# A change to a kernel

A Trainium2 kernel in Tile. Each change is traced through the code before it is run; then its result is given, and at the end why.

## The inputs

From the reference program:

~~~python
D_MODEL = 1024
BATCH = 1
SEQ = 512
DEPTH = 2
N_MIXERS = 2
N_SUBLAYERS = 3
ATTN_HEADS = 8
ATTN_HEAD_DIM = D_MODEL // (2 * ATTN_HEADS)
ATTN_V_DIM = 2 * ATTN_HEAD_DIM
Q_BLOCK = 128
NUM_BUCKETS = 32
MAX_DISTANCE = 128
HGRN_EXPAND = 128
HGRN_HEADS = D_MODEL // HGRN_EXPAND
HGRN_FORGET_DIM = HGRN_HEADS * HGRN_EXPAND
HGRN_HEAD_V = D_MODEL // HGRN_HEADS
HGRN_CHUNK = 64
D_FF = 2816
N_ATTN_LAYERS = (DEPTH + 1) // 2
N_HGRN_LAYERS = DEPTH // 2
EPS = 1e-6
DEPTH_2 = 1
GLA_HEADS = 4
GLA_DK = 48
GLA_DV = 96
GLA_GATE_RANK = 16
GLA_GATE_NORM = 16.0
GLA_CHUNK = 64
DSA_HEADS = 6
DSA_DH = 64
IDX_HEADS = 4
IDX_DIM = 32
TOPK_MAX = 256
QUERY_BLOCK = 128
POOL_GROUPS = 4
POOL_GC = 64
POOL_WINDOWS = (2, 4, 8, 16)
REL_BUCKETS = 32
REL_MAX_DIST = 128
GLA_W = GLA_HEADS * GLA_DV
DSA_W = DSA_HEADS * DSA_DH
POOL_W = POOL_GROUPS * POOL_GC
D_MIX = GLA_W + DSA_W + POOL_W
IN_COLS = sum(IN_SIZES)
_drawn_inputs = setup_inputs
def setup_inputs(seed=0):
    out = dict(first_inputs(seed))
    for name, value in second_inputs(seed + 1).items():
        if name != "x":
            out[name + "_2"] = value
    return out
def setup_inputs(seed=0):
    import zlib
    import numpy as np
    out = dict(_drawn_inputs(seed))
    spreads = {}
    factors = {'norm_g': 4.046,
     'attn_q_gain': 8.0,
     'attn_k_gain': 8.0,
     'attn_subln_gain': 8.0,
     'hgrn_out_gain': 25.08,
     'gla_gate_b_2': 18.137,
     'gla_norm_g_2': 22.685,
     'rel_bias_2': 64.0,
     'pool_scale_2': 18.654,
     'norm_g_2': 3.616,
     'gla_gate_w2_2': 3.954}
    for name, (base, spread) in spreads.items():
        noise = np.random.default_rng([zlib.crc32(name.encode()), seed]).standard_normal(out[name].shape)
        drawn = base * np.exp(spread * noise) if base else spread * noise
        out[name] = jnp.asarray(drawn.astype(out[name].dtype))
    for name, factor in factors.items():
        out[name] = (out[name] * factor).astype(out[name].dtype)
    return out
~~~

## The kernel

This version passes the check below. Parts that the changes do not touch are left out, as marked.

~~~python
import math
import numpy as np
import concourse.bass as bass
import concourse.tile as tile
from concourse import mybir
F32 = mybir.dt.float32
F32R = mybir.dt.float32r
I32 = mybir.dt.int32
AF = mybir.ActivationFunctionType
ALU = mybir.AluOpType
AX = mybir.AxisListType
PSUM = bass.MemoryType.PSUM
D = 1024
# ... lines 14 to 17 left out
EPS = 1e-6
NSUB = 6
def bf(t):
    return t.bitcast(F32)
class Stream:
# ... lines 23 to 29 stand in the diff
                    self.steps.append((None, self.ada, i, j))
                self.steps.append((None, self.done, i))
                continue
            for u in range(2):
                K = src.shape[3 - 1]
                n = len(self.halves)
                for a, b in pieces or [(0, K // 2), (K // 2, K)]:
                    self.steps.append((n, self.split, i, u, a, b))
                self.halves.append((key, u))
            self.steps.append((None, self.done, i))
        self.steps.reverse()
        for _ in range(raws):
            self.dma_one()
    def dma_one(self):
# ... lines 44 to 47 left out
        key, src, pieces = self.items[i]
        shape = src.shape[1:]
        n = math.prod(shape)
        t = self.k.p_raw.tile([128, 2048], F32, tag="raw", name="raw")
        if len(shape) == 2:
            v = t[:, :n].rearrange("p (a b) -> p a b", a=shape[0])
            self.k.nc.sync.dma_start(out=v, in_=src)
        else:
            v = t[:, :n].rearrange("p (a b c) -> p a b c", a=shape[0], b=shape[1])
            for p, q in pieces or [(0, shape[1])]:
                self.k.nc.sync.dma_start(out=v[:, :, p:q], in_=src[:, :, p:q])
        self.raw[i] = v
    def done(self, i):
        del self.raw[i]
# ... lines 62 to 64 left out
    def ada(self, i, j):
        self.k.ada_dot(self.items[i][0], self.raw[i], j)
    def split(self, i, u, a, b):
        k = self.k
        K, c = self.items[i][1].shape[2:]
        if self.late(i):
            c0 = self.items[i][0][2] * 4 + u * 2
            self.parts[self.n_made] = k.hh[:, c0:c0 + 2], k.hl[:, c0:c0 + 2]
        elif a == 0:
            hi = k.p_hi.tile([128, 1024], F32R, tag="hi", name="hi")
# ... lines 75 to 84 stand in the diff
        if n is None:
            if self.n_made >= self.target and self.n_made < len(self.halves):
                return False
        elif n >= self.target or (not self.k.h_dead if self.late(a[0]) else n >= self.n_free + self.bufs):
            return False
        self.steps.pop()
        f(*a)
        return True
# ... lines 93 to 98 stand in the diff
        n = self.n_got
        assert self.halves[n] == (key, u), (self.halves[n], key, u)
# ... lines 101 to 106 stand in the diff
        self.n_free += n
class Kernel:
    def __init__(self, ctx, tc, I, out, stages, dump):
        self.tc, self.nc, self.I, self.out, self.stages, self.dump = tc, tc.nc, I, out, stages, dump
        E = ctx.enter_context
        self.p_const = E(tc.tile_pool(name="const", bufs=1))
        self.p_x = E(tc.tile_pool(name="x", bufs=1))
        self.p_h = E(tc.tile_pool(name="h", bufs=1))
        self.p_raw = E(tc.tile_pool(name="raw", bufs=3))
# ... lines 116 to 119 left out
        self.p_ss = E(tc.tile_pool(name="ss", bufs=1, space=PSUM))
        self.table = None
        self.lo_engine = self.nc.vector
        self.live = []
        self.sums_held = self.h_dead = False
        self.low = None
    def ps(self, tag="p"):
        return self.p_ps.tile([128, 512], F32, tag=tag, name=tag, bufs=self.banks[tag])
    def sums(self):
        return self.p_ss.tile([128, 512], F32, tag="ss", name="ss")
    def tmp(self, name, bufs=None):
        return self.p_t.tile([128, 512], F32, tag=name, name=name, bufs=bufs)
    def act_table(self, n):
        if self.table != n:
            self.table = n
            self.nc.scalar.add_instruction(mybir.InstLoadActFuncSet(
                name=self.nc.get_next_instruction_name(), act_func_set_id=n, engine=mybir.EngineType.Activation,
                ins=[], outs=[]))
    def add(self, g):
        self.live.append([g, 0])
# ... lines 140 to 165 left out
    def ada_dot(self, key, w, j):
        nc = self.nc
        m = self.mod[:, key[1] + j:key[1] + j + 1]
        if self.lo_engine is nc.vector:
            nc.vector.scalar_tensor_tensor(out=w[:, j], in0=w[:, j], scalar=1.0, in1=self.cact, op0=ALU.mult,
                                           op1=ALU.mult, accum_out=m)
        else:
            nc.gpsimd.tensor_tensor(out=w[:, j], in0=w[:, j], in1=self.cact, op=ALU.mult)
            nc.scalar.activation(out=w[:, j], in_=w[:, j], func=AF.Copy, accum_out=m)
        if j:
            self.ada_end(key[1])
    def ada_end(self, c0):
# ... lines 178 to 181 left out
        if r < 16:
            g = sub * 8 + r // 2
            t = self.gain[:, g:g + 1]
# ... lines 185 to 196 left out
    def square(self, kt, c=slice(0, 512)):
# ... lines 198 to 207 left out
    def sum_most(self, c):
        if c.start == 0:
            self.ss = self.sums()
        self.nc.tensor.matmul(out=self.ss[:, c], lhsT=self.ones, rhs=self.ssq[:, c], start=True, stop=False)
    def sum_all(self, c):
        self.nc.tensor.matmul(out=self.ss[:, c], lhsT=self.ones, rhs=self.sq[:, c], start=False, stop=True)
        if c.start == 0:
            self.r, self.rt = self.tmp("rstd", bufs=1), self.tmp("t")
        self.seed(self.r[:, c], self.ss[:, c], D, self.rt[:, c])
    def rstd(self, c):
        self.newton(self.ss[:, c], D, self.r[:, c], self.rt[:, c])
        self.nc.vector.scalar_tensor_tensor(out=self.r[:, c], in0=self.rt[:, c], scalar=1.5, in1=self.r[:, c],
                                            op0=ALU.add, op1=ALU.mult)
    def seed(self, r, ss, n, t):
        nc = self.nc
        self.act_table(6)
        nc.scalar.activation(out=t, in_=ss, func=AF.Ln, scale=1.0 / n, bias=self.eps[0:t.shape[0]])
        nc.scalar.activation(out=r, in_=t, func=AF.Exp, scale=-0.5)
    def newton(self, ss, n, r, t):
# ... lines 227 to 237 stand in the diff
        R = slice(0, rows)
        src, sq = src[R], self.tmp("sq")[R]
        nc.scalar.activation(out=sq, in_=src, func=AF.Square)
        yield wait
        while self.sums_held:
            yield 1
        self.sums_held = True
        ss = self.sums()[R]
        nc.tensor.matmul(out=ss, lhsT=ones[R, R], rhs=sq, start=True, stop=True)
# ... lines 247 to 255 stand in the diff
    def normed(self, sub, kt, c=slice(0, 512)):
        nc = self.nc
        t = self.tmp("nt")[:, c]
        g = self.gain[:, sub * 8 + kt:sub * 8 + kt + 1]
# ... lines 260 to 262 left out
        self.lower()
        if sub < NSUB:
            s = self.shift(sub, kt)
            nc.scalar.activation(out=hh, in_=t, func=AF.Identity, bias=s)
            self.low = lambda: nc.vector.scalar_tensor_tensor(out=hl, in0=t, scalar=s, in1=bf(hh), op0=ALU.add,
                                                              op1=ALU.subtract)
        else:
            nc.scalar.activation(out=hh, in_=t, func=AF.Copy)
            self.low = lambda: nc.vector.tensor_tensor(out=hl, in0=t, in1=bf(hh), op=ALU.subtract)
    def lower(self):
        low, self.low = self.low, None
        if low:
            low()
    def split(self, hi, lo, src, engine=None):
        nc = self.nc
        nc.scalar.activation(out=hi, in_=src, func=AF.Copy)
        (engine or nc.vector).tensor_tensor(out=lo, in0=src, in1=bf(hi), op=ALU.subtract)
    def x_update(self, sub, nt, ps, last, c=slice(0, 512)):
# ... lines 281 to 284 left out
    def finish(self, sub, weights, inputs):
        W = self.W
# ... lines 287 to 311 left out
    def start_products(self, sub, emit):
# ... lines 313 to 332 left out
        for kt in range(4, KT):
            if kt < 6:
                self.normed(sub, kt + 2)
            if kt == 7:
                self.lower()
            emit(kt, None)
    def ffn(self, f, sub):
        nc, W = self.nc, self.W
        self.banks = {"p": 7}
        self.lo_engine = nc.vector
        gt = {}
        def evac(i, pa, pb):
# ... lines 345 to 351 left out
            self.split(hi, lo, g)
            gt[i] = (hi, lo)
        NF = 2
        halves = [W.get(("in", f, i), u) for i, u in ((0, 0), (0, 1), (1, 0))]
        pss = [self.ps() for _ in range(2 * NF)]
        done = []
        def product(j, kt, i):
            c = slice(0, 512) if i is None else self.HALVES[i]
            p, (wh, wl) = pss[j], halves[j]
# ... lines 361 to 363 left out
        def emit(kt, i):
            for j in range(3):
                product(j, kt, i)
            done.append((kt, i))
            if len(done) == 2:
                W.look(2)
            elif len(done) == 4:
                halves.append(W.get(("in", f, 1), 1))
# ... lines 372 to 380 left out
        for gi, (k0, k1) in enumerate(GROUPS):
            for i in range(max(k0, NF), k1):
                pair = []
                for u in range(2):
                    wh, wl = W.get(("in", f, i), u)
                    p = self.ps()
                    pair.append(p)
# ... lines 388 to 407 left out
    def plan(self):
        I = self.I
        def ada(i):
            return (("ada", 2 * i), I["ada"][i], None)
        def ffn(f, first):
            L = []
            for gi, (k0, k1) in enumerate(GROUPS):
                for i in range(k0, k1):
                    pieces = [(a, a + 2) for a in range(0, 8, 2)] if first and i < 2 else None
                    L.append((("in", f, i), I["w_in"][f, i], pieces))
                for q in range(4):
                    L.append((("down", f, gi, q), I["w_down%d" % gi][f, q], None))
            return L
# ... lines 421 to 424 left out
        for n, sub in enumerate(subs):
# ... lines 426 to 430 left out
            L, da = [], 0
            for j, it in enumerate(w):
                L.append(it)
# ... lines 434 to 436 left out
                while da < want:
                    L.append(a[da])
                    da += 1
            items += L
        return items
    def plan_attn(self):
        I = self.I
        L = [(("v", n, m), I["w_v"][n, m], None) for n in range(2) for m in range(2)]
        L += [(("qk", h), I["w_qk"][h], None) for h in range(8)]
        L += [(("o", q), I["w_o"][q], None) for q in range(4)]
        return L
    def toeplitz(self, src, heads, name):
# ... lines 449 to 451 left out
        nc.gpsimd.dma_start(out=rb[0:32, 0:heads], in_=src)
# ... lines 453 to 460 left out
        nc.gpsimd.dma_start(out=d2, in_=d1.rearrange("h (o j) -> h o j", o=1).to_broadcast([heads, 128, 640]))
        return d2
    def toeplitz_row(self, d, h, j=0):
        ap = d[h, 0, 127 + j:128 + j]
        return bass.AP(tensor=ap.tensor, offset=ap.offset, ap=[[639, 128], [1, 512 - j]])
    def attn(self, sub):
# ... lines 467 to 472 stand in the diff
        nc.gpsimd.tensor_scalar(out=gq[:, 2:3], in0=gq[:, 2:3], scalar1=1.0 - li, scalar2=None, op0=ALU.mult)
        nc.gpsimd.tensor_scalar(out=gq[:, 0:1], in0=gq[:, 0:1], scalar1=0.125, scalar2=None, op0=ALU.mult)
        lam = C.tile([128, 4, 64], F32, name="lam")
        nc.gpsimd.dma_start(out=lam, in_=I["attn_lambda"].to_broadcast([128, 4, 64]))
        ls = C.tile([128, 2], F32, name="ls")
        KZ = [[C.tile([128, 512], F32, name="kz%d%d" % (b, c)) for c in range(2)] for b in range(2)]
# ... lines 479 to 481 left out
        vt = C.tile([128, 4, 1024], F32, name="vt")
# ... lines 483 to 485 left out
                                           op0=ALU.mult, op1=ALU.mult, accum_out=ls[:, j:j + 1])
        self.act_table(6)
        nc.scalar.activation(out=ls, in_=ls, func=AF.Exp)
        nlam = gq[:, 3:4]
# ... lines 490 to 496 stand in the diff
                qs[h] = P.tile([128, 512], F32, tag="qn", name="qn")
                outs = [(qs[h], every)]
            else:
                outs = [(KZ[h % 2][c][c * 64:c * 64 + 64], slice(c * 64, c * 64 + 64)) for c in range(2)]
            return self.normalize(pq, 64, self.bd64, gq[:, u:u + 1], outs, 4, lambda: made.add((u, h)))
        def core(h):
            tb = P.tile([128, 512], F32, tag="tb", name="tb")
            nc.scalar.dma_start(out=tb, in_=self.toeplitz_row(self.ta, h))
            yield 8 if h < 7 else 6
            while (0, h) not in made or (1, h) not in made:
                yield 1
            qn = qs.pop(h)
# ... lines 509 to 534 left out
            def turn(qt):
                p, st = pp.pop(qt)
                if qt == 0:
                    aTs.append(P.tile([128, 4, 512], F32, tag="aT", name="aT", bufs=1))
# ... lines 539 to 543 left out
                nc.scalar.activation(out=aT[:, 0:qt + 1, qt * 128:qt * 128 + 128],
                                     in_=ps[:, 0:(qt + 1) * 128].rearrange("p (b q) -> p b q", q=128), func=AF.Copy)
# ... lines 546 to 548 left out
            for j in range(16):
                for f, *a in plan.get(j, []):
                    f(*a)
                yield 1
            po = self.ps("po")
# ... lines 554 to 560 stand in the diff
                pq = self.ps()
                W.look(4 if h == 7 else 1)
# ... lines 563 to 568 stand in the diff
                self.add(chain(pq, u, h))
            self.add(core(h))
        self.out_proj(sub, oa, "o")
    def out_proj(self, sub, oa, name):
        W = self.W
        half = lambda m: W.get((name, m // 2), m % 2)
        ch, ps = [], []
        def product(m, kt):
            wh, wl = ch[m]
            self.mm3(ps[m], wh[:, kt], wl[:, kt], self.hh[:, kt], self.hl[:, kt], kt == 0, kt == KT - 1)
            self.tick()
        joins = (0, 0, 2, 4, 6)
# ... lines 581 to 586 stand in the diff
                    product(m, kt)
                elif joins[m] == kt:
                    ch.append(half(m))
                    W.look(4 - m)
                    ps.append(self.ps("p" if m < 4 else "s"))
# ... lines 592 to 594 left out
        self.lo_engine = self.nc.vector
        self.split(self.hh[:, 7], self.hl[:, 7], oa[:, 7])
# ... lines 597 to 605 left out
        for kt in range(KT):
# ... lines 607 to 611 left out
    def plan_hgrn(self):
        I = self.I
        L = [(("i", n, m), I["w_i"][n, m], None) for n in range(2) for m in range(2)]
        for h in range(0, 8, 2):
            L += [(("qf", h), I["w_qf"][h], None), (("g", h), I["w_g"][h // 2], None),
                  (("qf", h + 1), I["w_qf"][h + 1], None)]
        L[-2:] = L[:-3:-1]
        L += [(("ho", q), I["w_ho"][q], None) for q in range(4)]
        return L
    def hgrn(self, sub):
        nc, W, I, C, P = self.nc, self.W, self.I, self.p_a1, self.p_a2
        self.banks = {"p": 4, "s": 2, "po": 1}
# ... lines 624 to 631 stand in the diff
        for t in AT2:
            nc.gpsimd.memset(t, 0.0)
        vt = C.tile([128, 4, 1024], F32, name="vt")
        self.token_major(sub, vt, "i")
        nc.vector.tensor_tensor(out=lb[:, 1], in0=lb[:, 0], in1=lb[:, 0], op=ALU.subtract)
        self.act_table(6)
        nc.scalar.activation(out=lb[:, 1], in_=lb[:, 1], func=AF.Exp)
        nc.vector.reciprocal(out=lb[:, 2], in_=lb[:, 1])
        nc.vector.tensor_tensor(out=lb[:, 1], in0=lb[:, 1], in1=lb[:, 2], op=ALU.mult)
# ... lines 641 to 647 stand in the diff
            AT = AT2[h % 2]
# ... lines 649 to 670 stand in the diff
                m *= 2
                yield 2
            ps = self.ps("s")
            for c in range(3):
                t = slice(c * 128, c * 128 + 128)
                nc.tensor.transpose(out=ps[:, t], in_=k[:, t], identity=self.ident)
            kT = P.tile([128, 384], F32, tag="kT", name="kT", bufs=1)
            nc.scalar.activation(out=kT, in_=ps[:, 0:384], func=AF.Copy)
            yield 2
            po = self.ps("po")
# ... lines 681 to 686 left out
            nc.scalar.activation(out=st[:, 0], in_=pst[:, 0:128], func=AF.Copy)
# ... lines 688 to 690 left out
            yield 1
            for c in range(4):
                t = slice(c * 128, c * 128 + 128)
                nc.tensor.matmul(out=po[:, t], lhsT=vt[:, c, hs], rhs=AT[:, c], start=True, stop=c == 0)
                if c:
                    nc.tensor.matmul(out=po[:, t], lhsT=st[:, c - 1], rhs=q[:, t], start=False, stop=True)
                if c == 1:
# ... lines 698 to 703 stand in the diff
            W.look(4 if key == ("g", 6) else 1)
# ... lines 705 to 710 stand in the diff
            return p
        def inputs(h):
            pq = proj(("qf", h), 0)
            q = P.tile([128, 512], F32, tag="q", name="q")
            nc.scalar.activation(out=q, in_=pq, func=AF.Copy)
# ... lines 716 to 722 left out
            nc.scalar.activation(out=k, in_=k, func=AF.Copy, scale=lb[:, 3, h:h + 1])
            self.add(core(h, q, f, k))
        def outputs(h):
            for u in range(2):
# ... lines 727 to 731 left out
                gates[h + u] = g
# ... lines 733 to 742 left out
        self.out_proj(sub, oa, "ho")
    def token_major(self, sub, vt, name):
        nc, W = self.nc, self.W
        tok = [slice(tt * 128, tt * 128 + 128) for tt in range(4)]
        for n in range(2):
            ch = [W.get((name, n, m), u) for m in range(2) for u in range(2)]
            pv = [self.ps(t) for t in (("p", "p", "p", "p"), ("s", "s", "po", "p"))[n]]
# ... lines 750 to 763 left out
            for tt in range(4):
                nc.scalar.activation(out=vt[:, tt, n * 512:(n + 1) * 512], in_=pv[tt], func=AF.Copy)
    def plan_mix(self):
        I = self.I
        L = [(("ta", m), I["m_ta"][m], None) for m in range(2)]
        L += [(("f", j), I["m_f"][j], None) for j in range(5)]
        L += [(("tb", m), I["m_tb"][m], None) for m in range(2)]
        L += [(("f", j), I["m_f"][j], None) for j in range(5, 10)]
        L += [(("wo", n, m), I["m_wo"][n, m], None) for n in range(2) for m in range(2)]
        return L
    def slot(self, tag, dtype=F32, n=1):
        return self.p_a1.tile([128, 512] if n == 1 else [128, n, 512], dtype, tag=tag, name=tag)
    def wait_for(self, *names):
        while not self.made.issuperset(names):
            self.tick()
    def mix(self, sub):
        nc, W, I, C = self.nc, self.W, self.I, self.p_a1
        self.banks = {"p": 4, "s": 2, "po": 1}
        self.lo_engine = nc.gpsimd
        self.made, self.gla_b = set(), {}
# ... lines 784 to 816 left out
        small = C.tile([128, 4, 52], F32, name="small")
        gv = C.tile([128, 4, 384], F32, tag="V", name="gv")
# ... lines 819 to 821 left out
        w2 = C.tile([128, 2, 128], F32, tag="w2", name="w2")
        km = [slot("m%d" % e) for e in range(2)]
        A = [C.tile([128, 4, 128], F32, tag="A%d" % e, name="A") for e in range(2)]
# ... lines 825 to 831 left out
        mask = C.tile([128, 128], I32, name="gmask")
# ... lines 833 to 880 left out
        self.wait_for("scored", "gates")
# ... lines 882 to 930 left out
        parts = {}
        def split(k, y, high, low):
            parts[k] = high, low
            self.split(high, low, y, nc.gpsimd)
# ... lines 935 to 945 left out
        ss = C.tile([128, 4, 6], F32, name="fst")
# ... lines 947 to 974 left out
        ps = [self.ps() for _ in range(4)]
# ... lines 976 to 979 left out
                late = [self.p_raw.tile([128, 2048], F32, tag="raw", name="late") for _ in range(3)]
# ... lines 981 to 1058 left out
    def gla(self, qk, gv, yg, cst, mask, km, A, st):
# ... lines 1060 to 1062 left out
        c4 = lambda t: t.rearrange("p (c t) -> p c t", t=128)
        chunk = [slice(c * 128, c * 128 + 128) for c in range(4)]
        for p in range(2):
# ... lines 1066 to 1084 left out
            qs = self.slot("n0")
# ... lines 1086 to 1095 left out
            for i in range(2):
                pa = self.ps("s")
                for e in range(2):
# ... lines 1099 to 1103 left out
                    nc.vector.copy_predicated(
                        out=A[i][keys, :, 128 - n:],
                        mask=mask[keys, 128 - n:].rearrange("p (a t) -> p a t", a=1).to_broadcast([64, 4, n]),
                        data=c4(pa)[keys, :, 128 - n:])
# ... lines 1108 to 1127 left out
            for i in range(2):
                h = 2 * p + i
                po = self.ps("po")
# ... lines 1131 to 1148 left out
        nc, I, P = self.nc, self.I, self.nc.gpsimd
# ... lines 1150 to 1171 left out
    def dsa(self, dv, M, moff, yd, spare):
        nc = self.nc
        units = [(h, qt) for h in range(6) for qt in range(4)]
        tbs, pps, aTs, outs = {}, {}, {}, {}
# ... lines 1176 to 1186 left out
        def mask(n):
# ... lines 1188 to 1212 left out
        def turn(n):
# ... lines 1214 to 1220 left out
            nc.scalar.activation(out=aTs[n][:, 0:(qt + 1) * 128], in_=ps[:, 0:(qt + 1) * 128], func=AF.Copy)
        def values(n):
            h, qt = units[n]
            j, e = divmod(h, 2)
            if e == 0 and qt == 0:
                outs[j] = self.ps("po")
            aT = aTs.pop(n)
            for b in range(qt + 1):
                nc.tensor.matmul(out=outs[j][e * 64:e * 64 + 64, qt * 128:qt * 128 + 128],
                                 lhsT=dv[:, b, h * 64:h * 64 + 64], rhs=aT[:, b * 128:b * 128 + 128],
                                 start=b == 0, stop=b == qt)
            if e and qt == 3:
                y = yd[j]
                nc.vector.tensor_tensor(out=y, in0=outs[j], in1=y, op=ALU.mult)
                high = self.slot(("B0", "B1", "g00")[j], F32R)
                low = self.slot(("g10", "yd0", "yd1")[j], F32R)
                self.split(high, low, y, nc.gpsimd)
                self.dsa_out[j] = high, low
                self.made.add(("dsa", j))
        load(0)
        t = 0
        steps = ((0, mask), (2, scores), (4, weigh), (6, turn), (9, values))
        while len(self.dsa_out) < 3:
            for at, f in reversed(steps):
                n, odd = divmod(t - at, 2)
                if n < 24 and n >= 0 and not odd:
                    if f is scores:
                        while units[n][0] // 2 not in self.dsa_in:
                            yield 1
                    if f is mask and units[n][1] == 0 and n + 4 < 24:
# ... lines 1251 to 1253 left out
            yield 1
    def start(self):
        nc, I, C = self.nc, self.I, self.p_const
        self.x = self.p_x.tile([128, KT, S], F32, name="x")
        for kt in range(0, KT, 2):
            nc.scalar.dma_start(out=self.x[:, kt:kt + 2], in_=I["x"][:, kt:kt + 2])
        self.adab = C.tile([128, 144], F32, name="adab")
        self.normg = C.tile([128, 56], F32, name="normg")
        self.mod = C.tile([128, 144], F32, name="mod")
        self.gain = C.tile([128, 56], F32, name="gain")
        self.cact = C.tile([128, D], F32, name="cact")
        nc.gpsimd.dma_start(out=self.cact, in_=I["c"].to_broadcast([128, D]))
        nc.gpsimd.dma_start(out=self.adab, in_=I["ada_b"])
        nc.gpsimd.dma_start(out=self.normg, in_=I["norm_g"])
        self.ones = C.tile([128, 128], F32, name="ones")
        nc.vector.memset(self.ones, 1.0)
        self.ident = C.tile([128, 128], F32, name="ident")
        nc.gpsimd.dma_start(out=self.ident, in_=I["ident"])
        self.bd64 = C.tile([128, 128], F32, name="bd64")
# ... lines 1273 to 1275 left out
        self.later = C.tile([128, 128], F32, name="later")
        nc.gpsimd.dma_start(out=self.later, in_=I["later"])
        self.eps = C.tile([128, 1], F32, name="eps")
        nc.vector.memset(self.eps, EPS)
        nc.scalar.activation(out=self.cact, in_=self.cact, func=AF.Silu)
        nc.vector.tensor_copy(out=self.gain[:, 48:56], in_=self.normg[:, 48:56])
# ... lines 1282 to 1285 left out
        for kt in range(KT):
# ... lines 1287 to 1298 left out
        psum = lambda: tc.tile_pool(name="ps", bufs=1, space=PSUM, reuse_waits="tile")
# ... lines 1300 to 1318 left out
def onehot():
    d = 511 - np.arange(640)
    df = np.maximum(d, 1).astype(np.float32)
    large = 16 + (np.log(df / np.float32(16)) / np.float32(math.log(8)) * np.float32(16)).astype(np.int32)
    b = np.where(d < 16, np.maximum(d, 0), np.minimum(large, 31))
    o = np.zeros((33, 640), np.float32)
    o[b[d >= 0], np.nonzero(d >= 0)[0]] = 1.0
# ... lines 1326 to 1336 stand in the diff
    o = {}
    x = np.asarray(a["x"])[0]
    o["x"] = f(x.T.reshape(8, 128, S).transpose(1, 0, 2))
    o["c"] = f(np.asarray(a["c"]).reshape(1, D))
    aw = np.asarray(a["ada_w"]).reshape(2, D, 3, 3, 8, 128)
    ss = aw[:, :, :, [1, 0]].transpose(0, 2, 4, 5, 3, 1).reshape(6, 8, 128, 2, D)
    gg = aw[:, :, :, 2].reshape(2, D, 3, 4, 2, 128).transpose(0, 2, 3, 5, 4, 1).reshape(6, 4, 128, 2, D)
    o["ada"] = f(np.concatenate([ss, gg], 1).reshape(72, 128, 2, D))
    ab = np.asarray(a["ada_b"]).reshape(6, 3, 8, 128)
    o["ada_b"] = f(np.concatenate([ab[:, [1, 0]].transpose(0, 2, 1, 3).reshape(6, 16, 128), ab[:, 2]], 1)
                   .reshape(144, 128).T)
    ng = np.concatenate([np.asarray(a["norm_g"]).reshape(6, D), np.asarray(a["norm_g_2"]).reshape(1, D)])
    o["norm_g"] = f(ng.reshape(56, 128).T)
    wi = np.asarray(a["ffn_w_in"]).reshape(4, 8, 128, 2, FT, 128)
    o["w_in"] = f(wi.transpose(0, 4, 2, 3, 1, 5))
    wd = np.asarray(a["ffn_w_down"]).reshape(4, FT, 128, 4, 2, 128)
    wq = np.asarray(a["attn_w_qkv"])[0].reshape(8, 128, 3, 1024)
    o["w_qk"] = f(wq[:, :, :2].reshape(8, 128, 2, 8, 128).transpose(3, 1, 2, 0, 4))
    o["w_v"] = f(wq[:, :, 2].reshape(2, 2, 2, 128, 2, 512).transpose(4, 0, 3, 1, 2, 5))
    o["w_o"] = f(np.asarray(a["attn_w_o"])[0].reshape(8, 128, 4, 2, 128).transpose(2, 1, 3, 0, 4))
    g = lambda n: np.asarray(a[n])[0]
    o["attn_gains"] = f(np.stack([np.tile(g("attn_q_gain"), 2), np.tile(g("attn_k_gain"), 2),
                                  g("attn_subln_gain")], 1))
    wh = np.asarray(a["hgrn_w_in"])[0].reshape(8, 128, 4, 8, 128)
    o["w_qf"] = f(wh[:, :, :2].transpose(3, 1, 2, 0, 4))
    o["w_g"] = f(wh[:, :, 3].reshape(8, 128, 4, 2, 128).transpose(2, 1, 3, 0, 4))
    o["w_i"] = f(wh[:, :, 2].reshape(2, 2, 2, 128, 2, 512).transpose(4, 0, 3, 1, 2, 5))
    o["w_ho"] = f(np.asarray(a["hgrn_w_o"])[0].reshape(8, 128, 4, 2, 128).transpose(2, 1, 3, 0, 4))
# ... lines 1365 to 1370 stand in the diff
        wm[:, :, off[i]:off[i + 1]] for i in range(14)]
    ta = np.concatenate([gv, wi, ki, gz], 2)
    o["m_ta"] = f(ta.reshape(2, 2, 2, 128, 436).transpose(0, 3, 1, 2, 4))
    o["m_tb"] = f(dv.reshape(2, 2, 2, 128, 384).transpose(0, 3, 1, 2, 4))
    qk = [t[:, :, c:c + 128] for c in (0, 128, 256) for t in (dq, dk)]
    mf = np.concatenate([qi, gq, gk, pu, pgate, dgate, *qk, ggate], 2)
    o["m_f"] = f(mf.reshape(8, 128, 10, 2, 128).transpose(2, 1, 3, 0, 4))
    o["m_wo"] = f(g("w_out_2").reshape(2, 2, 2, 128, 2, 512).transpose(4, 0, 3, 1, 2, 5))
    o["final_g"] = f(np.asarray(a["final_norm_g_2"]).reshape(1, D))
    w2 = np.zeros((16, 2, 2, 64), np.float32)
    w2[:, :, :, :48] = g("gla_gate_w2_2").reshape(16, 2, 2, 48)
    o["gla_w2"] = w2.reshape(16, 2, 128)
    cols = np.zeros((4, 2, 64), np.float32)
    cols[:2, :, :48] = g("gla_gate_b_2").reshape(2, 2, 48)
    cols = cols.reshape(4, 128)
    cols[2, :96] = g("gla_norm_g_2")
    o["gla_cols"] = f(cols.T)
    i = np.arange(128)
    o["gla_mask"] = (i[:, None] <= i[None]).astype(np.int32)
    o["later"] = np.where(i[None] > i[:, None], np.float32(-1e30), np.float32(0))
    o["rel_bias_2"] = f(a["rel_bias_2"])
    pw = np.zeros((2, 2, 64, 2, 64), np.float32)
    for e in range(2):
        pw[:, e, :, e] = g("pool_w_2").reshape(2, 2, 64, 64)[:, e]
    o["pool_w"] = f(pw.reshape(2, 128, 128).transpose(1, 0, 2))
    o["pool_scale"] = f(g("pool_scale_2").reshape(2, 128).T)
    cnt = np.minimum(np.arange(S)[None] + 1, np.array((2, 4, 8, 16))[:, None]).astype(np.float32)
    o["pool_rc"] = f(np.repeat(1.0 / cnt, 64, 0).astype(np.float32).reshape(2, 128, S).transpose(1, 0, 2))
    o["attn_lambda"] = f(np.asarray(a["attn_lambda"]).reshape(1, 4, 64))
    o["rel_bias"] = f(a["rel_bias"])
    o["ident"] = np.eye(128, dtype=np.float32)
# ... lines 1402 to 1405 left out
def build(nc, arrays, out_shape, stages=tuple(range(7))):
    from contextlib import ExitStack
    I = {n: nc.dram_tensor(f"in_{n}_dram", a.shape, mybir.dt.from_np(a.dtype), kind="ExternalInput").ap()
# ... lines 1409 to 1413 left out
def kernel(**inputs):
    import concourse.bacc as bacc
    from concourse.bass_utils import run_bass_kernel_spmd
# ... lines 1417 to 1420 left out
    return r.results[0]["out_0_dram"].reshape(1, S, D)
~~~

## The check

Each version is built for the chip and then run in the instruction-level simulator with its race detector on. The run must end, and the outputs must be finite and agree with the reference within bounds. A version can fail by a data race, a semaphore race, a deadlock, NaN or inf, wrong values, a read of memory that it has not written, or a refusal by the build. The simulator fills memory that was never written with NaN and refuses most reads of bytes that still belong to an earlier tile. Tile gives a tile its slot at its first write; tiles of one tag take their slots in the order in which the code first writes them, while other ready work may be reordered; a deadlock over slots is found when the kernel is built. The race detector takes semaphore waits and drains, with what follows from them, as order. Queue order serves between TensorE's matmuls and transposes, except in the row-tile case below; on another engine it does not order a compute instruction's write after an earlier compute instruction's read, whatever the distance. It also counts as data races, when nothing orders them, two engines on one PSUM bank and 32-partition quadrant, reads included; two matmuls from different row tiles of one tiling mode into one bank and quadrant; and two Pool instructions in which different Q7 cores both read or both write the same 16 partitions, the cores being counted from each operand's start partition. A wait on an engine's compute instruction covers its earlier compute instructions. Most reads of SBUF or PSUM bytes last written under another tensor's name are refused, padding included.

## Change 1, to the kernel above

~~~diff
--- before.py
+++ after.py
@@ -23,7 +23,7 @@
     def __init__(self, k, items, raws=3, bufs=5):
         self.k, self.items, self.raws, self.bufs = k, items, raws, bufs
         self.n_dma = self.n_made = self.n_got = self.n_free = self.target = 0
-        self.raw, self.parts, self.halves, self.steps = {}, {}, [], []
+        self.raw, self.parts, self.halves, self.steps, self.low = {}, {}, [], [], None
         for i, (key, src, pieces) in enumerate(items):
             if key[0] == "ada":
                 for j in range(2):
@@ -75,10 +75,17 @@
             lo = k.p_lo.tile([128, 1024], F32R, tag="lo", name="lo")
             self.parts[self.n_made] = [t[:, :K * c].rearrange("p (k c) -> p k c", k=K) for t in (hi, lo)]
         h, l = self.parts[self.n_made]
-        k.split(h[:, a:b], l[:, a:b], self.raw[i][:, u, a:b], k.lo_engine)
+        h, l, w, engine = h[:, a:b], l[:, a:b], self.raw[i][:, u, a:b], k.lo_engine
+        k.nc.scalar.activation(out=h, in_=w, func=AF.Copy)
+        self.low = lambda: engine.tensor_tensor(out=l, in0=w, in1=bf(h), op=ALU.subtract)
         if b == K:
             self.n_made += 1
+    def lower(self):
+        low, self.low = self.low, None
+        if low:
+            low()
     def tick(self):
+        self.lower()
         if not self.steps:
             return False
         n, f, *a = self.steps[-1]
@@ -93,6 +100,7 @@
     def flush(self):
         while self.tick():
             pass
+        self.lower()
     def look(self, n=1):
         self.target = min(max(self.target, self.n_got + n), len(self.halves))
     def get(self, key, u):
@@ -101,6 +109,8 @@
         self.look()
         while self.n_made <= n:
             assert self.tick(), (key, u)
+        if self.n_made == n + 1:
+            self.lower()
         self.n_got += 1
         return self.parts.pop(n)
     def free(self, n=1):
@@ -227,11 +237,6 @@
         nc = self.nc
         nc.vector.scalar_tensor_tensor(out=t, in0=ss, scalar=n * EPS, in1=r, op0=ALU.add, op1=ALU.mult)
         nc.vector.scalar_tensor_tensor(out=t, in0=t, scalar=-0.5 / n, in1=r, op0=ALU.mult, op1=ALU.mult)
-    def scaled(self, outs, src, gain, r, t):
-        nc = self.nc
-        nc.vector.scalar_tensor_tensor(out=r, in0=src, scalar=gain, in1=r, op0=ALU.mult, op1=ALU.mult)
-        for out, p in outs:
-            nc.vector.scalar_tensor_tensor(out=out, in0=t[p], scalar=1.5, in1=r[p], op0=ALU.add, op1=ALU.mult)
     def normalize(self, src, n, ones, gain, outs, wait, then=lambda: None,
                   rows=128):
         nc = self.nc
@@ -247,9 +252,14 @@
         r, t = self.tmp("nt")[R], self.tmp("t")[R]
         self.seed(r, ss, n, t)
         yield 2
-        self.newton(ss, n, r, t)
+        stt = nc.vector.scalar_tensor_tensor
+        stt(out=t, in0=ss, scalar=n * EPS, in1=r, op0=ALU.add, op1=ALU.mult)
         yield 1
-        self.scaled(outs, src, gain[R], r, t)
+        stt(out=t, in0=t, scalar=-0.5 / n, in1=r, op0=ALU.mult, op1=ALU.mult)
+        stt(out=r, in0=src, scalar=gain[R], in1=r, op0=ALU.mult, op1=ALU.mult)
+        yield 1
+        for out, p in outs:
+            stt(out=out, in0=t[p], scalar=1.5, in1=r[p], op0=ALU.add, op1=ALU.mult)
         then()
         yield 1
         self.sums_held = False
@@ -467,6 +477,7 @@
         nc, W, I, C, P = self.nc, self.W, self.I, self.p_a1, self.p_a2
         self.banks = {"p": 4, "s": 2, "po": 1}
         self.lo_engine = nc.gpsimd
+        self.made = set()
         li = 0.8 - 0.6 * math.exp(-0.3 * 0)
         gq = C.tile([128, 4], F32, name="gq")
         nc.gpsimd.dma_start(out=gq[:, 0:3], in_=I["attn_gains"])
@@ -490,7 +501,7 @@
         nc.vector.scalar_tensor_tensor(out=nlam, in0=ls[:, 1:2], scalar=-li, in1=ls[:, 0:1],
                                        op0=ALU.add, op1=ALU.subtract)
         oa = C.tile([128, 8, 512], F32, name="oa")
-        qs, made = {}, set()
+        qs, made = {}, self.made
         every = slice(0, 128)
         def chain(pq, u, h):
             if u == 0:
@@ -554,7 +565,7 @@
             for kt in range(4):
                 nc.tensor.matmul(out=po[:, kt * 128:512], lhsT=vt[:, kt, h * 128:h * 128 + 128],
                                  rhs=aTs[0][:, kt, kt * 128:512], start=(kt == 0), stop=(kt == 3))
-            yield from self.normalize(po, 128, self.ones, gq[:, 2:3], [(oa[:, h], every)], 4)
+            yield from self.normalize(po, 128, self.ones, gq[:, 2:3], [(oa[:, h], every)], 4, lambda: self.made.add(h))
         for h in range(8):
             for u in range(2):
                 wh, wl = W.get(("qk", h), u)
@@ -563,6 +574,7 @@
                 for kt in range(KT):
                     self.mm3(pq, wh[:, kt], wl[:, kt], self.hh[:, kt], self.hl[:, kt], kt == 0, kt == KT - 1)
                     if h == 7 and u == 1 and kt >= 3:
+                        self.wait_for(kt - 3)
                         self.split(self.hh[:, kt - 3], self.hl[:, kt - 3], oa[:, kt - 3], nc.gpsimd)
                     self.tick()
                 W.free()
@@ -581,6 +593,7 @@
         for kt in range(KT - 1):
             if kt in (2, 6):
                 i = 5 if kt == 2 else 6
+                self.wait_for(i)
                 self.split(self.hh[:, i], self.hl[:, i], oa[:, i])
             for m in range(5):
                 if joins[m] < kt:
@@ -624,8 +637,10 @@
         self.lo_engine = nc.vector
         og = C.tile([128, 8], F32, name="og")
         nc.gpsimd.dma_start(out=og, in_=I["hgrn_gain"])
-        masks = C.tile([128, 8, 128], I32, name="masks")
-        nc.gpsimd.dma_start(out=masks, in_=I["hgrn_masks"])
+        masks = C.tile([128, 1, 128], I32, name="masks")
+        nc.gpsimd.dma_start(out=masks, in_=I["hgrn_diagonal"])
+        half_masks = C.tile([128, 7, 64], I32, name="half_masks")
+        nc.gpsimd.dma_start(out=half_masks, in_=I["hgrn_masks"])
         lb = C.tile([128, 4, 8], F32, name="lb")
         nc.gpsimd.dma_start(out=lb[:, 0], in_=I["hgrn_lb"])
         AT2 = [C.tile([128, 4, 128], F32, name="AT%d" % j) for j in range(2)]
@@ -641,7 +656,7 @@
         nc.vector.tensor_tensor(out=lb[:, 2], in0=lb[:, 1], in1=lb[:, 1], op=ALU.subtract)
         nc.vector.tensor_scalar(out=lb[:, 3], in0=lb[:, 2], scalar1=-1.0, scalar2=1.0, op0=ALU.mult, op1=ALU.add)
         oa = C.tile([128, 8, 512], F32, name="oa")
-        gates = {}
+        gates, self.made = {}, set()
         every = slice(0, 128)
         def core(h, q, f, k):
             yield 4
@@ -649,22 +664,33 @@
             c4 = lambda t: t.rearrange("p (c t) -> p c t", c=4)
             def level(mask):
                 ps = self.ps("s")
+                n, m = (128, 128) if mask == 0 else (64, 2 ** (mask - 1))
+                odd = lambda t: t if mask == 0 else t.rearrange("p (b e m) -> p b e m", e=2, m=m)[:, :, 1]
                 for c in range(4):
                     t = slice(c * 128, c * 128 + 128)
-                    nc.tensor.matmul(out=ps[:, t], lhsT=k[:, t], rhs=q[:, t], start=True, stop=True)
-                nc.vector.copy_predicated(out=AT, mask=masks[:, mask:mask + 1].to_broadcast([128, 4, 128]), data=c4(ps))
-            level(0)
+                    nc.tensor.matmul(out=ps[:, c * n:c * n + n], lhsT=k[:, t], rhs=odd(q[:, t]), start=True, stop=True)
+                if mask == 0:
+                    out, which = AT, masks[:, 0]
+                else:
+                    out, which = AT.rearrange("p c (b e m) -> p c b e m", e=2, m=m)[:, :, :, 1], half_masks[:, mask - 1]
+                blocks = lambda t: t if mask == 0 else t.rearrange("p c (b m) -> p c b m", m=m)
+                which = which.rearrange("p (a t) -> p a t", a=1).to_broadcast([128, 4, n])
+                return lambda: nc.vector.copy_predicated(out=out, mask=blocks(which),
+                                          data=blocks(ps[:, 0:4 * n].rearrange("p (c t) -> p c t", c=4)))
+            keep = level(0)
             nc.vector.tensor_tensor(out=q, in0=q, in1=f, op=ALU.mult)
+            keep()
             yield 2
             tot, m, n = f, 1, 512
             for mask in range(1, 8):
-                level(mask)
+                keep = level(mask)
                 n //= 2
                 v = lambda t: t.rearrange("p (n e m) -> p n e m", e=2, m=m)
                 T = tot.rearrange("p (n e) -> p n e", e=2)
                 bc = lambda e: T[:, :, e:e + 1].to_broadcast([128, n, m])
                 nc.vector.tensor_tensor(out=v(q)[:, :, 1], in0=v(q)[:, :, 1], in1=bc(0), op=ALU.mult)
-                nc.gpsimd.tensor_tensor(out=v(k)[:, :, 0], in0=v(k)[:, :, 0], in1=bc(1), op=ALU.mult)
+                nc.vector.tensor_tensor(out=v(k)[:, :, 0], in0=v(k)[:, :, 0], in1=bc(1), op=ALU.mult)
+                keep()
                 new = P.tile([128, 256], F32, tag="tot", name="tot", bufs=3)[:, 0:n]
                 nc.gpsimd.tensor_tensor(out=new, in0=T[:, :, 0], in1=T[:, :, 1], op=ALU.mult)
                 tot = new
@@ -698,6 +724,7 @@
                     yield 1
             yield from self.normalize(po, 128, self.ones, og[:, h:h + 1], [(oa[:, h], every)], 3)
             nc.vector.tensor_tensor(out=oa[:, h], in0=oa[:, h], in1=gates.pop(h), op=ALU.mult)
+            self.made.add(h)
         def proj(key, u):
             wh, wl = W.get(key, u)
             p = self.ps()
@@ -705,6 +732,7 @@
             for kt in range(KT):
                 self.mm3(p, wh[:, kt], wl[:, kt], self.hh[:, kt], self.hl[:, kt], kt == 0, kt == KT - 1)
                 if (key, u) == (("g", 6), 1) and kt >= 3:
+                    self.wait_for(kt - 3)
                     self.split(self.hh[:, kt - 3], self.hl[:, kt - 3], oa[:, kt - 3], nc.gpsimd)
                 self.tick()
             W.free()
@@ -1326,11 +1354,10 @@
     o[32, d < 0] = -1e30
     return o
 def level_masks():
-    i = np.arange(128)
-    L = [i[:, None] == i[None]]
+    i, j = np.arange(128), np.arange(64)
+    L = []
     for m in (1, 2, 4, 8, 16, 32, 64):
-        b = i // m
-        L.append((b[:, None] % 2 == 0) & (b[None] == b[:, None] + 1))
+        L.append((i[:, None] // m == 2 * (j[None] // m)))
     return np.ascontiguousarray(np.stack(L, 1).astype(np.int32))
 def pack(a):
     f = lambda t: np.ascontiguousarray(t)
@@ -1365,6 +1392,7 @@
     o["hgrn_gain"] = f(g("hgrn_out_gain").reshape(8, 128).T)
     o["hgrn_lb"] = f(g("hgrn_lb_logits").reshape(8, 128).T)
     o["hgrn_masks"] = level_masks()
+    o["hgrn_diagonal"] = np.eye(128, dtype=np.int32).reshape(128, 1, 128)
     wm = np.asarray(a["w_in_2"])[0].reshape(8, 128, 3380)
     off = np.cumsum([0, 192, 192, 384, 16, 384, 384, 384, 384, 384, 128, 32, 4, 256, 256])
     (gq, gk, gv, gz, ggate, dq, dk, dv, dgate, qi, ki, wi, pu, pgate) = [
~~~

### Trace

1. The diff, hunk by hunk.
- `Stream.__init__`, `split`, `lower`, `tick`, `flush`, `get`: the `lo` subtraction of a weight piece is held in `self.low` and traced later. Touches tags `hi`, `lo`, `raw`, late `hh`/`hl` slices.
- `scaled` removed; `normalize` inlines Newton and scaling with one more `yield 1`. Touches `nt`, `t`, `ss`, `sums_held`.
- `attn`: `self.made`, with head numbers added; `wait_for` before splits of `oa`.
- `out_proj`: `wait_for(i)` for i = 5, 6.
- `hgrn`: `masks` [128,1,128], `half_masks` [128,7,64]; `self.made`; `level` uses a half-width `rhs` and returns `keep`; the `k` multiply moves from GpSimd to VectorE; `made.add(h)`, `wait_for`.
- `level_masks`, `hgrn_diagonal` on the host.

2. Can a pending `low` be overwritten before it is traced? `split` runs only through `f(*a)` in `tick`, whose first line is `self.lower()`, so the slot is empty whenever `split` fills it. The lambda captures `h, l, w, engine` as locals of that call.

3. Can a matmul read `lo` before its subtraction is traced? In `get` with n = `n_got`, the loop ends with `n_made >= n + 1`. If `n_made == n + 1`, the explicit `self.lower()` traces the pending piece. If `n_made > n + 1`, a later split ran through `tick`, which traced half n's last piece first. Late parts in `hh`/`hl` also leave through `get`. Both cases are covered.

4. Does the `raw` slot outlive the deferred read? `done(i)` is a step of `tick`, so `lower()` comes before it and before any following `dma_one`. The three `late` raw tiles in `mix` are allocated outside `tick`; their writers (lines 981 to 1058) are left out. For `lo`: the tile is made at `a == 0` and first written one tick later, always before the next `split`, so first writes keep code order.

5. `normalize` arithmetic. Old: t = (ss + n·EPS)·r; t = t·(−0.5/n)·r; r = src·gain·r; out = (t + 1.5)·r. The new four calls are identical in order and operands. One PSUM input each (`ss`, then `src`). The same-engine orders are Tile's to insert.

6. Lifetimes stretch by one step: `r` (tag `nt`), `t` (tag `t`), `src` in PSUM, `sums_held`. Since `sums_held` is taken before `r, t` are made and released after the last `stt`, two `normalize` calls never hold these tags together. Other users of `nt`/`t` (`normed`, `sum_all`) and the pool's `bufs` (lines 116 to 119) are partly left out. For `po` (one bank): the next core's `ps("po")` write waits for this core's read of `src`. That read, `stt(out=r, in0=src…)`, follows the same number of yields as the old `scaled`, so, counted from where a `normalize` takes `sums_held`, its `po` or `pq` is released at the same step as before. Counted so, the second Newton call, the final write to `outs`, `then()` and the release of `sums_held` move one step later.

7. Who reads `outs` one step too early? In `attn`, `core` waits on `(0, h)`, `(1, h)` in `made`, added by `then()` after the write. `oa[:, 0..4]` are guarded by `wait_for(kt - 3)`, kt = 3..7, and `oa[:, 5]`, `oa[:, 6]` by `wait_for(i)`. Integers and tuples share the set without clash. `wait_for` terminates: cores 0..6 are added before h = 7, u = 1. In `hgrn`, `gates.pop(h)` needs its gate; key `("g", 6)` is projected last, but heads 0..5 use earlier gates, and head 6 is awaited only in `out_proj`, after `outputs(6)`.

8. The remaining read is `self.split(self.hh[:, 7], self.hl[:, 7], oa[:, 7])`, which gains no `wait_for`. Lines 592 to 594 before it are left out. Could the kt loop's ticks alone have covered core(7)? The loop has at most 5 × 7 = 35 products, one tick each. Attention core(7) needs 6 + 16 + 4 + 2 + 1 = 29 steps before, 30 after, plus waits on its chains, which now end at least a step later. In `hgrn`, core(7) needs 4 + 2 + 14 + 2 + 1 + 1 + 3 + 2 + 1 + 1 = 31 steps before and 32 after, starting ahead of the two gate projections (16 ticks). The printed counts leave room; the exact margin in `attn` depends on the omitted lines. In `mix`, the callers of `normalize` inside `gla` are also left out.

9. Mask values. Old mask for block size m: key block b even, query block b + 1. New: column j of the half-width product is position j % m of odd block 2·(j // m) + 1. Mask is i // m == 2·(j // m). For m = 1, j = 5: query 11, key 10. For m = 8, j = 20: query block 5, key block 4 (rows 32..39). For m = 64, j = 63: query 127, keys 0..63. These match the old definition. The index `half_masks[:, mask - 1]` pairs mask 1 with m = 1, and `2 ** (mask - 1)` equals the loop's `m` at that call (doubled after). The stack has shape [128, 7, 64], matching the tile.

10. Matmul shapes. Mask 0: `ps[:, c*128:…]`, columns 0..511. Masks 1..7: outputs at 0, 64, 128, 192, width 64, one bank, each with `start=True, stop=True`. The Trainium skill, PSUM, states that a first matmul clears bits and not data, so earlier column blocks survive. `rhs` is [128, 64/m, m] with step 2m, later dims inside the row; for m = 1 it is a step-2 fp32 read, with 64 elements against 64 output columns. For masks 1..7 `keep` reads only columns 0..255, all written.

11. `copy_predicated` operands. `out` is [p, 4, 64/m, m]: the `e` index removed, three free dims. For m = 1: steps 128, 2, and a unit dim; for m = 64: [4, 1, 64]. `mask` is broadcast to [128, 4, 64] with step 0 and then its last dim is split into (b m), giving steps 0, m, 1. `data` has the same shape. One PSUM input, SBUF inputs start at partition 0. The Trainium skill, SBUF, gives the operand encoding a 4-D layout of steps and counts; whether this instruction accepts three free dims, or a strided `out` beside contiguous `data`, the Trainium skill does not say. `AT` is zeroed by the memset and positions not selected keep their value.

12. Deferring `keep`. It reads `ps`, which the intervening `q`/`k` multiplies do not touch, and no `yield` lies between `level` and `keep()`, so no other `s` tile is allocated in between. The matmuls read `q`, `k` before the in-place multiplies in program order; Tile orders these write-after-read pairs. The moved `k` multiply has both inputs at partition 0, the same shape as the `q` line beside it. `tot` (3 buffers) is read by VectorE and GpSimd, reads only, and written by GpSimd.

13. Space: masks fall from 4096 to 512 + 1792 = 2304 bytes per partition. `hgrn_diagonal` enters `I` through `arrays`, int32 to int32, no cast.

14. Weighing. No printed line leads to a certain fault. The riskiest new access is the matmul read of a deferred `lo`, closed by `if self.n_made == n + 1: self.lower()` together with the first line of `tick`. Residual risks, by order met: a build refusal of the four-dimensional `copy_predicated` operands, then an early read of `oa[:, 7]` or of a `gla` output after the added yield, decided in omitted lines. The forecast is a pass.

Verdict before the run: it passes the check (chance of passing: 66 in 100).

### Result

The version passed the check.

## Why change 1 passed

A near version read memory that it had not written, or went out of bounds:

~~~text
RuntimeError: Attempt to read data for sbuf tensor oa_3279 (id: 393) accessed memory that's potentially conflicting with
  - glo_1728 (line 351, 
~~~

From that version to this one (the hunks that bear on the fault; 6 others are left out):

~~~diff
--- before.py
+++ after.py
@@ -468,4 +478,5 @@
         self.banks = {"p": 4, "s": 2, "po": 1}
         self.lo_engine = nc.gpsimd
+        self.made = set()
         li = 0.8 - 0.6 * math.exp(-0.3 * 0)
         gq = C.tile([128, 4], F32, name="gq")
@@ -491,5 +502,5 @@
                                        op0=ALU.add, op1=ALU.subtract)
         oa = C.tile([128, 8, 512], F32, name="oa")
-        qs, made = {}, set()
+        qs, made = {}, self.made
         every = slice(0, 128)
         def chain(pq, u, h):
@@ -555,5 +566,5 @@
                 nc.tensor.matmul(out=po[:, kt * 128:512], lhsT=vt[:, kt, h * 128:h * 128 + 128],
                                  rhs=aTs[0][:, kt, kt * 128:512], start=(kt == 0), stop=(kt == 3))
-            yield from self.normalize(po, 128, self.ones, gq[:, 2:3], [(oa[:, h], every)], 4)
+            yield from self.normalize(po, 128, self.ones, gq[:, 2:3], [(oa[:, h], every)], 4, lambda: self.made.add(h))
         for h in range(8):
             for u in range(2):
@@ -564,4 +575,5 @@
                     self.mm3(pq, wh[:, kt], wl[:, kt], self.hh[:, kt], self.hl[:, kt], kt == 0, kt == KT - 1)
                     if h == 7 and u == 1 and kt >= 3:
+                        self.wait_for(kt - 3)
                         self.split(self.hh[:, kt - 3], self.hl[:, kt - 3], oa[:, kt - 3], nc.gpsimd)
                     self.tick()
@@ -582,4 +594,5 @@
             if kt in (2, 6):
                 i = 5 if kt == 2 else 6
+                self.wait_for(i)
                 self.split(self.hh[:, i], self.hl[:, i], oa[:, i])
             for m in range(5):
@@ -644,5 +657,5 @@
         nc.vector.tensor_scalar(out=lb[:, 3], in0=lb[:, 2], scalar1=-1.0, scalar2=1.0, op0=ALU.mult, op1=ALU.add)
         oa = C.tile([128, 8, 512], F32, name="oa")
-        gates = {}
+        gates, self.made = {}, set()
         every = slice(0, 128)
         def core(h, q, f, k):
@@ -710,4 +725,5 @@
             yield from self.normalize(po, 128, self.ones, og[:, h:h + 1], [(oa[:, h], every)], 3)
             nc.vector.tensor_tensor(out=oa[:, h], in0=oa[:, h], in1=gates.pop(h), op=ALU.mult)
+            self.made.add(h)
         def proj(key, u):
             wh, wl = W.get(key, u)
@@ -717,4 +733,5 @@
                 self.mm3(p, wh[:, kt], wl[:, kt], self.hh[:, kt], self.hl[:, kt], kt == 0, kt == KT - 1)
                 if (key, u) == (("g", 6), 1) and kt >= 3:
+                    self.wait_for(kt - 3)
                     self.split(self.hh[:, kt - 3], self.hl[:, kt - 3], oa[:, kt - 3], nc.gpsimd)
                 self.tick()
~~~

The weak place is the split of `oa` into `hh`/`hl`. `oa[:, h]` is written at the end of the generator `core(h)`, while the splits are traced from the main loop. In the earlier passing kernel only the count of ticks put the write first for heads 0 to 6. The change adds a `yield 1` to `normalize`, so the final `stt(out=out, ...)` is traced later: by that step, and by the longer waits of other `normalize` calls for `sums_held`, which is now held one step longer.

The rule comes from the code and the message: a read traced before its writer can meet bytes that still belong to an earlier tile, and the simulator refuses most such reads. The near version has no `wait_for` before these splits, and its run read `oa_3279` over bytes conflicting with `glo_1728`. The message names neither mixer nor head; likely one of `oa[:, kt - 3]` or `oa[:, i]` was split too early.

This version closes that with `self.wait_for(kt - 3)` (heads 0 to 4) and `self.wait_for(i)` (heads 5, 6), fed by `self.made.add(h)` after the write: as `then` in `attn`, after the gate multiply in `hgrn`. The split of `oa[:, 7]` stands unguarded in the printed lines of both versions; what orders it is left out.

The versions also differ in the deferred `low` and `keep()`; guards alone: not run. On a chip such a split would likely carry stale bytes into the output projection: not run.

The trace in hindsight. Step 7 decided it: `wait_for` guards `oa[:, 0..4]`, `oa[:, 5]` and `oa[:, 6]`. Step 14 ranked the deferred `lo` read as riskiest; the near run points to `oa`.

Step 8's count for `hgrn` core(7) holds: the printed yields before the gate multiply are 4 + 2 + 14 + 2 + 1 + 1 + 3 + 2 + 1 + 1 + 1, so 32 after the change and 31 before. Step 6 is false in listing `src` in PSUM among the lifetimes that a `normalize`'s own added `yield 1` stretches: its last read, `stt(out=r, in0=src, ...)`, follows the same yields as the old `scaled`, as that step itself goes on to say.

Steps 4, 6, 7 (gate order) and 8 rested on left-out lines. The pass settles, for build and simulator, the `copy_predicated` operands, the `oa[:, 7]` read and the `gla` outputs.

To carry over. When a change adds a `yield` to a generator that writes a tile read from the main loop, list every reader of that tile and check that each one waits on a marker set after the last write, or comes after the generator has been run to its end, since a count of ticks that sufficed before may now fall short.
